# A change to a kernel

A Trainium2 kernel in Tile. Each change is traced through the code before it is run; then its result is given, and at the end why.

## The inputs

From the reference program:

~~~python
D_MODEL = 1024
BATCH = 1
SEQ = 512
DEPTH = 1
N_MEM = 256
BLOCK = 128
FOX_HEADS = 8
FOX_HD = 64
SWA_HEADS = 8
SWA_KV_HEADS = 2
SWA_HD = 64
WINDOW = 128
MEM_HEADS = 4
MEM_HD = 128
N_BRANCH = 3
PEER_HEADS = 8
N_KEYS = 128
N_EXPERTS = N_KEYS * N_KEYS
PEER_QD = 256
PEER_TOPK = 16
PEER_CHUNK = 128
EPS = 1e-6
NEG_INF = -1e30
FOX_W = FOX_HEADS * FOX_HD
SWA_W = SWA_HEADS * SWA_HD
SWA_KV_W = SWA_KV_HEADS * SWA_HD
MEM_W = MEM_HEADS * MEM_HD
IN_WIDTHS = (FOX_W, FOX_W, FOX_W, FOX_HEADS, SWA_W, SWA_KV_W, SWA_KV_W, MEM_W, N_BRANCH * D_MODEL)
IN_COLS = 3 * FOX_W + FOX_HEADS + SWA_W + 2 * SWA_KV_W + MEM_W + N_BRANCH * D_MODEL
kernel_name = 'hybrid_fox_swa_mem_peer_block'
_drawn_inputs = setup_inputs
def setup_inputs(seed: int = 0) -> dict:
    key = jax.random.key(seed)
    ks = jax.random.split(key, 25)
    L = DEPTH
    D = D_MODEL
    def nrm(k, shape, scale):
        return scale * jax.random.normal(k, shape, jnp.float32)
    return {
        'x': nrm(ks[0], (BATCH, SEQ, D), 1.0),
        'mem': nrm(ks[1], (BATCH, N_MEM, D), 1.0),
        'norm1_g': 1.0 + nrm(ks[2], (L, D), 0.02),
        'w_in': nrm(ks[3], (L, D, IN_COLS), D ** -0.5),
        'b_gate': nrm(ks[4], (L, N_BRANCH * D), 0.02),
        'b_forget': 2.0 + nrm(ks[5], (L, FOX_HEADS), 0.5),
        'fox_q_g': 1.0 + nrm(ks[6], (L, FOX_HD), 0.02),
        'fox_k_g': 1.0 + nrm(ks[7], (L, FOX_HD), 0.02),
        'swa_q_g': 1.0 + nrm(ks[8], (L, SWA_HD), 0.02),
        'swa_k_g': 1.0 + nrm(ks[9], (L, SWA_HD), 0.02),
        'swa_sinks': nrm(ks[10], (L, SWA_HEADS), 0.5),
        'mem_norm_g': 1.0 + nrm(ks[11], (L, D), 0.02),
        'w_mem_kv': nrm(ks[12], (L, D, 2 * MEM_W), D ** -0.5),
        'mem_q_g': 1.0 + nrm(ks[13], (L, MEM_HD), 0.02),
        'mem_k_g': 1.0 + nrm(ks[14], (L, MEM_HD), 0.02),
        'w_fox_o': nrm(ks[15], (L, FOX_W, D), FOX_W ** -0.5),
        'w_swa_o': nrm(ks[16], (L, SWA_W, D), SWA_W ** -0.5),
        'w_mem_o': nrm(ks[17], (L, MEM_W, D), MEM_W ** -0.5),
        'w_out': nrm(ks[18], (L, D, D), D ** -0.5),
        'norm2_g': 1.0 + nrm(ks[19], (L, D), 0.02),
        'w_peer_q': nrm(ks[20], (L, D, PEER_HEADS * PEER_QD), D ** -0.5),
        'peer_keys1': nrm(ks[21], (L, PEER_HEADS, N_KEYS, PEER_QD // 2), (PEER_QD // 2) ** -0.5),
        'peer_keys2': nrm(ks[22], (L, PEER_HEADS, N_KEYS, PEER_QD // 2), (PEER_QD // 2) ** -0.5),
        'peer_u': nrm(ks[23], (L, N_EXPERTS, D), D ** -0.5),
        'peer_v': nrm(ks[24], (L, N_EXPERTS, D), (PEER_HEADS * PEER_TOPK) ** -0.5),
    }
def setup_inputs(seed=0):
    import zlib
    import numpy as np
    out = dict(_drawn_inputs(seed))
    spreads = {}
    factors = {'norm1_g': 6.286,
     'b_gate': 8.0,
     'fox_q_g': 8.0,
     'fox_k_g': 8.0,
     'swa_q_g': 8.0,
     'swa_k_g': 8.0,
     'swa_sinks': 105.589,
     'mem_norm_g': 8.0,
     'mem_q_g': 8.0,
     'mem_k_g': 8.0,
     'norm2_g': 47.834}
    for name, (base, spread) in spreads.items():
        noise = np.random.default_rng([zlib.crc32(name.encode()), seed]).standard_normal(out[name].shape)
        drawn = base * np.exp(spread * noise) if base else spread * noise
        out[name] = jnp.asarray(drawn.astype(out[name].dtype))
    for name, factor in factors.items():
        out[name] = (out[name] * factor).astype(out[name].dtype)
    return out
~~~

## The kernel

This version passes the check below. Parts that the changes do not touch are left out, as marked.

~~~python
from contextlib import ExitStack
import concourse.bass as bass
import concourse.tile as tile
from concourse import mybir
from concourse._compat import with_exitstack
F32 = mybir.dt.float32
F32R = mybir.dt.float32r
BF16 = mybir.dt.bfloat16
I32 = mybir.dt.int32
U32 = mybir.dt.uint32
AF = mybir.ActivationFunctionType
OP = mybir.AluOpType
AX = mybir.AxisListType
S, D, NB, KC = 512, 1024, 4, 8
NMEM = 256
EPS = 1e-6
TOPK = 16
PH = 8
NK = 128
NJ = PH * TOPK
NC = 64
GROUPS = ((0,), (1, 2, 3))
BIG = 3
DENSE = (2, 3)
ND = len(DENSE)
TD = 128 * ND
FIRST_U, COVER, DURING, AFTER = 8, 24, 25, 0
KEPT = FIRST_U + COVER
SPILT = (128 - KEPT) // 2
AMONG, UNWEIGHED = 1.0, 14
LAG = FIRST_U + COVER + DURING + AFTER
GA_LATE = 6
URING = 6
VFAR = 3
PLAIN_ROWS, V_EARLY = 12, 5
GQ_AT, GQ_PARTS = 1, 4
RAW_MORE = 5
STEPS_U = 4
SPARE, STEPS_N = 4, 0.8
AHD = 3
GSPLIT = 4
GT = 4
TG = 16
GK = 8
WSLOT = 4 * 264
AHEAD, ROWS_IN, MORE = 4, 5, 2
LATER = 400
PACE = {"search": 9.0, "choose": 8.0, "rows": 3.5}
EARLY_ROWS, PER_ROW = 176, 4.6
@with_exitstack
def tile_block(ctx: ExitStack, tc: tile.TileContext, t: dict, out: bass.AP):
    nc = tc.nc
    V, A, PE, G = nc.vector, nc.scalar, nc.tensor, nc.gpsimd
    consts = ctx.enter_context(tc.tile_pool(name="consts", bufs=1))
    big = ctx.enter_context(tc.tile_pool(name="big", bufs=1))
    small = ctx.enter_context(tc.tile_pool(name="small", bufs=4))
    psum = ctx.enter_context(tc.tile_pool(name="psum", bufs=2, space=bass.MemoryType.PSUM))
    dram = ctx.enter_context(tc.tile_pool(name="dram", bufs=1, space=bass.MemoryType.DRAM))
    wp = ctx.enter_context(tc.tile_pool(name="wp", bufs=3))
    ep = ctx.enter_context(tc.tile_pool(name="ep", bufs=1, side="right"))
    BANKS = {"mm": 2, "tg": 1, "tp": 2, "sc": 2, "acc": 1}
    def bank(tag):
        return psum.tile([128, 512], F32, tag=tag, name=tag, bufs=BANKS[tag])
    side, credit, inside, pace = [iter(())], [0.0], [False], ["search"]
    def pump(part=1.0):
        if inside[0]:
            return
        inside[0] = True
        credit[0] += part * PACE[pace[0]]
        while credit[0] > 0:
            if pace[0] == "search":
                cost = next(side[0], None)
            else:
                with tc.high_priority(-LATER):
                    cost = next(side[0], None)
            if cost is None:
                credit[0] = 0.0
                break
            credit[0] -= cost
        inside[0] = False
    due, share = [0.0], [0.0]
    early, loads = [], [0]
    def load_raw(src, n):
        loads[0] += 1
        pool = early[0] if early and loads[0] % (RAW_MORE + 3) >= 3 else wp
        raw = pool.tile([128, WSLOT], F32, tag="raw", name="raw")
        fill(raw, src, n)
        return raw
    def fill(raw, src, n):
        if len(src.shape) == 3:
            nc.sync.dma_start(raw[:, :n].rearrange("p (c w) -> p c w", c=src.shape[0]), src.rearrange("c p w -> p c w"))
        else:
            nc.sync.dma_start(raw[:, :n], src)
    def load(src, n, w, fetch=None):
        pump()
        raw = (fetch or load_raw)(src, n * w)
        hi = wp.tile([128, WSLOT], F32R, tag="whi", name="whi")
        A.copy(hi[:, :n * w], raw[:, :n * w])
        return raw[:, :n * w], hi[:, :n * w], n, src.shape[0] if len(src.shape) == 3 else 1
    def rest(loaded, pool):
        raw, hi, n, c = loaded
        w = raw.shape[1]
        lo = wp.tile([128, WSLOT], F32R, tag="wlo", name="wlo")[:, :w]
        due[0] += pool
        if due[0] >= 1.0:
            due[0] -= 1.0
            G.tensor_tensor(lo, raw, hi.bitcast(F32), op=OP.subtract)
        else:
            V.tensor_sub(lo, raw, hi.bitcast(F32))
        if c > 1:
            return [x.rearrange("p (c n w) -> p n c w", c=c, n=n) for x in (hi, lo)]
        return [x.rearrange("p (n w) -> p n w", n=n) for x in (hi, lo)]
    def load_split(src, n, w, pool=None, fetch=None):
        return rest(load(src, n, w, fetch), share[0] if pool is None else pool)
    def split(hi, lo, src):
        A.copy(hi, src)
        V.tensor_sub(lo, src, hi.bitcast(F32))
    def mm3(ps, l, r, first=True, last=True):
        (lh, ll), (rh, rl) = l, r
        PE.matmul(ps, lh, rh, start=first, stop=False)
        PE.matmul(ps, lh, rl, start=False, stop=False)
        PE.matmul(ps, ll, rh, start=False, stop=last)
    def small_f(n, tag, bufs=None):
        return small.tile([128, n], F32, tag=tag, name=tag, **({"bufs": bufs} if bufs else {}))
    def wide(tag, nb, dt=F32):
        slot = big.tile([128, (1 if tag == "mg0" else BIG) * D], dt, tag=tag, name=tag)
        return slot[:, :nb * D]
    def by_token(x):
        return x.rearrange("p (b d) -> p b d", d=D)
    def by_k(x):
        return x.rearrange("p (k s) -> p k s", k=KC)
    def chunks(x):
        return [x[:, k] for k in range(x.shape[1])]
    def pair(nb):
        return [by_k(wide(tag, nb, F32R)) for tag in ("hhi", "hlo")]
    xg = by_token(wide("mg0", 1))
    cst = consts.tile([128, 5, 128], F32, name="cst")
    for hf in range(2):
# ... lines 139 to 141 left out
    gcol = consts.tile([128, 46], F32, name="gcol")
    nc.sync.dma_start(gcol, t["g_cols"])
    g1, g2, gm = gcol[:, 0:8], gcol[:, 8:16], gcol[:, 16:24]
    g_fq, g_fk, g_sq, g_sk, g_mq, g_mk = (gcol[:, 24 + i:25 + i] for i in range(6))
    eps = consts.tile([128, 24], F32, name="eps")
    V.memset(eps, EPS)
    mhalf = consts.tile([128, 24], F32, name="mhalf")
    V.memset(mhalf, -0.5)
    def rsqrt_mean(ss, n, size):
        v = small.tile([128, 24], F32, tag="rsv", name="rsv")[:, :n]
        y = small.tile([128, 24], F32, tag="rsy", name="rsy")[:, :n]
        V.scalar_tensor_tensor(v, ss, 1.0 / size, eps[:, :n], op0=OP.mult, op1=OP.add)
        G.tensor_tensor(y, v, mhalf[:, :n], op=OP.pow)
        return y
    def squares(x, dst):
        junk = big.tile([128, D], BF16, tag="junk", name="junk")
        A.activation(junk[:, :x.shape[1]], x, AF.Square, accum_out=dst)
    def new_sums(parts):
        return small.tile([128, BIG, 4], F32, tag="sums", name="sums", bufs=2)[:, :, :parts]
    def factors(sums, nb):
        ss = small_f(BIG, "rss", 2)[:, :nb]
        V.reduce_sum(ss, sums[:, :nb], axis=AX.X)
        return rsqrt_mean(ss, nb, D)
    def diagonals(r, nb):
        dg = small.tile([128, BIG, 128], F32, tag="dg", name="dg", bufs=1)
        for b in range(nb):
            A.activation(dg[:, b], ident, AF.Copy, scale=r[:, b:b + 1])
        return dg
    def turn(xs, g, hi, lo, dg=None, tags=("tp", "sc")):
        w = 128 * len(xs)
        for dc in range(KC):
            ps = bank(tags[dc % len(tags)])
            for b, x in enumerate(xs):
                dst, src = ps[:, b * 128:(b + 1) * 128], x[:, dc * 128:(dc + 1) * 128]
                if dg is None:
                    PE.transpose(dst, src, ident)
                else:
                    PE.matmul(dst, src, dg[:, b], start=True, stop=True)
            A.activation(hi[dc], ps[:, :w], AF.Copy, scale=g[:, dc:dc + 1])
            if lo:
                V.scalar_tensor_tensor(lo[dc], ps[:, :w], g[:, dc:dc + 1], hi[dc].bitcast(F32),
                                       op0=OP.mult, op1=OP.subtract)
    def norm_t(xs, sums, g, hi, lo, tags=("tp", "sc")):
        turn(xs, g, hi, lo, diagonals(factors(sums, len(xs)), len(xs)), tags)
    xsum = new_sums(2)
    for hf in range(2):
        squares(xg[:, 0, hf * 512:(hf + 1) * 512], xsum[:, 0, hf:hf + 1])
    first_w = [load_raw(t["w_skvf"][half], 4 * 264) for half in range(2)]
    nc.sync.dma_start(cst[:, 1:], t["c_mats"][:, 1:])
    pre = ExitStack()
    pp = pre.enter_context(tc.tile_pool(name="pp", bufs=2))
    hT = [chunks(by_k(x)) for x in (ep.tile([128, D], F32R, tag="own", name="own"),
                                    pp.tile([128, D], F32R, name="ownlo", bufs=1))]
    norm_t([xg[:, 0]], xsum, g1, *hT)
    identb = consts.tile([128, 128], BF16, name="identb")
    V.tensor_copy(identb, ident)
    hb = consts.tile([128, 24], F32, name="hb")
    nc.sync.dma_start(hb, t["b_gate_cols"])
    hbh = consts.tile([128, 24], F32, name="hbh")
# ... lines 201 to 204 left out
    grow = consts.tile([128, 16], F32, name="grow")
    rows = t["g_rows"]
    nc.sync.dma_start(grow, bass.AP(tensor=rows.tensor, offset=rows.offset, ap=[[0, 128], [1, 16]]))
    b_forget, sinks = grow[:, 0:8], grow[:, 8:16]
    causb = consts.tile([128, 128], BF16, name="causb")
    V.tensor_copy(causb, caus)
    nsink = consts.tile([128, 8], F32, name="nsink")
    V.tensor_scalar(nsink, sinks, -1.0, None, op0=OP.mult)
    distb = pp.tile([128, 256], BF16, name="distb", bufs=1)
    slope = pp.tile([128, 8, 128], BF16, name="slope", bufs=1)
    raw = wp.tile([128, WSLOT], F32, tag="raw", name="raw")
    nc.sync.dma_start(raw[:, :256], t["c_dist"])
    V.tensor_copy(distb, raw[:, :256])
    for h in range(8):
        A.mul(slope[:, h], ident, 2.0 ** -(h + 1))
    def gemm_nat(lhs, src, n, nb, use, more=None, fetch=None):
        w = [load_split(src[half], 4, n, fetch=fetch) for half in range(2)]
        for b in range(nb):
            ps = bank("mm")[:, :n]
            tok = slice(b * 128, (b + 1) * 128)
            for dc in range(KC):
                wh, wl = (x[:, dc % 4] for x in w[dc // 4])
                mm3(ps, (lhs[0][dc][:, tok], lhs[1][dc][:, tok]), (wh, wl), dc == 0, dc == KC - 1 and not more)
            if more:
                PE.matmul(ps, ones, more, start=False, stop=True)
            use(b, ps)
    def gemm_plain(lhs, src, n, use, fetch):
        ps = bank("mm")[:, :n]
        for half in range(2):
            pump()
            raw = fetch(src[half], 4 * n)
            if len(src[half].shape) == 3:
                w = raw[:, :4 * n].rearrange("p (c k w) -> p k c w", c=src[half].shape[0], k=4)
            else:
                w = raw[:, :4 * n].rearrange("p (k w) -> p k w", k=4)
            for k in range(4):
                dc = 4 * half + k
                PE.matmul(ps, lhs[dc], w[:, k], start=dc == 0, stop=dc == KC - 1)
        use(0, ps)
    def halves(two):
        return two[:, :, :512], two[:, :, 512:]
    def gemm_tr(h, src):
        w = load_split(src, 8, 128)
        ps = bank("mm")[:, :h[0][0].shape[1]]
        for dc in range(KC):
            mm3(ps, (w[0][:, dc], w[1][:, dc]), (h[0][dc], h[1][dc]), dc == 0, dc == KC - 1)
        return ps
    def heads(lhs, src, nb, nh, hd, pad=0, n=None, also=None, fetch=None):
        z = pp.tile([128, BIG, 4 * 66], F32, tag="qn", name="qn")
        z = z[:, :nb, :nh * (hd + pad)].rearrange("p b (h d) -> p b h d", h=nh)
        ss = small_f(BIG * 4, "hss")[:, :nb * nh]
        def use(b, ps):
            A.copy(z[:, b, :, :hd], ps[:, :nh * hd].rearrange("p (h d) -> p h d", h=nh))
            sq = pp.tile([128, 256], F32, tag="sq", name="sq")[:, :nh * hd]
            A.square(sq, ps[:, :nh * hd])
            V.reduce_sum(ss[:, b * nh:b * nh + nh], sq.rearrange("p (h d) -> p h d", h=nh), axis=AX.X)
            if also:
                also(b, ps)
        gemm_nat(lhs, src, n or nh * hd, nb, use, fetch=fetch)
        r = rsqrt_mean(ss, nb * nh, hd)
        for b in range(nb):
            if nb < BIG:
                V.tensor_mul(z[:, b, :, :hd], z[:, b, :, :hd],
                             r[:, b * nh:b * nh + nh, None].to_broadcast([128, nh, hd]))
                continue
            for h in range(nh):
                A.activation(z[:, b, h, :hd], z[:, b, h, :hd], AF.Copy, scale=r[:, b * nh + h:b * nh + h + 1])
        return z
    def tr_heads(dst, qn, g, pieces):
        nb = qn.shape[1]
        w = 128 * nb
        per = 512 // w
        for n, i0 in enumerate(range(0, len(pieces), per)):
            ps = bank(("tg", "tp")[n % 2])
            some = pieces[i0:i0 + per]
            k = some[0](0).shape[1]
            for i, f in enumerate(some):
                for b in range(nb):
                    PE.transpose(ps[:k, i * w + b * 128:i * w + (b + 1) * 128], f(b), ident)
            A.activation(dst[:k, i0:i0 + len(some)], ps[:k, :len(some) * w].rearrange("p (i s) -> p i s", s=w),
                         AF.Copy, scale=g[:k])
    def p_t(p, tiles):
        ps = bank("tp")
        for i in range(tiles):
            PE.transpose(ps[:, i * 128:(i + 1) * 128], p[:, i * 128:(i + 1) * 128], ident)
        pT = pp.tile([128, 512], F32, tag="pT", name="pT")
        A.copy(pT[:, :tiles * 128], ps[:, :tiles * 128])
        return pT
    def new_p():
        return pp.tile([128, 512], F32, tag="p", name="p")
    def new_oT(g):
        return tuple(pp.tile([128, 4, BIG * 128], F32R, tag=n, name=n, bufs=1)[:, :, :128 * len(GROUPS[g])]
                     for n in ("ohi", "olo"))
    def finish(oT, po, den, nh, hd, i0, lb):
        w = nh * hd
        V.reciprocal(den, den)
        o = pp.tile([128, 512], F32, tag="o", name="o", bufs=1)
        V.tensor_mul(o[:, :w].rearrange("p (h d) -> p h d", h=nh), po[:, :w].rearrange("p (h d) -> p h d", h=nh),
                     den[:, :, None].to_broadcast([128, nh, hd]))
        ps = bank("tp")
        for i in range(w // 128):
            PE.transpose(ps[:, i * 128:(i + 1) * 128], o[:, i * 128:(i + 1) * 128], ident)
        dst = slice(i0, i0 + w // 128), slice(lb * 128, (lb + 1) * 128)
        split(oT[0][:, dst[0], dst[1]], oT[1][:, dst[0], dst[1]], ps[:, :w].rearrange("p (u t) -> p u t", t=128))
    sv = pp.tile([128, NB, 128], F32, name="sv", bufs=1)
    skT = pp.tile([128, 1, S], F32, name="skT", bufs=1)
    xf = consts.tile([128, NB, 8], F32, name="xf")
    cum = consts.tile([128, NB, 8], F32, name="cum")
    def skvf(g, hT):
        bl = GROUPS[g]
        nb = len(bl)
        bs = slice(bl[0], bl[0] + nb)
        def also(b, ps):
            A.copy(sv[:, bl[b]], ps[:, 128:256])
            V.tensor_add(xf[:, bl[b]], ps[:, 256:264], b_forget)
        skn = heads(hT, t["w_skvf"], nb, 2, 64, n=264, also=also, fetch=(lambda src, n: first_w.pop(0)) if g == 0 else None)
        tr_heads(skT[:, :, bl[0] * 128:(bl[0] + nb) * 128], skn, g_sk,
                 [lambda b: skn[:, b].rearrange("p h d -> p (h d)")])
        ab = small.tile([128, BIG, 8], F32, tag="ab", name="ab", bufs=2)[:, :nb]
        A.activation(ab, xf[:, bs], AF.Abs)
        A.activation(ab, ab, AF.Exp, scale=-1.0)
        A.activation(ab, ab, AF.Ln, bias=1.0)
        V.scalar_tensor_tensor(xf[:, bs], xf[:, bs], 0.0, ab, op0=OP.min, op1=OP.subtract)
        ps = bank("tg")
        for i, b in enumerate(bl):
            for j in range(b):
                PE.matmul(ps[:, i * 8:i * 8 + 8], ones, xf[:, j], start=j == 0, stop=False)
            PE.matmul(ps[:, i * 8:i * 8 + 8], tri, xf[:, b], start=b == 0, stop=True)
        V.tensor_copy(cum[:, bs].rearrange("p b h -> p (b h)"), ps[:, :nb * 8])
    def memory():
        mx = by_token(wide("mg1", 2))
        for b in range(2):
            nc.sync.dma_start(mx[:, b], t["mem"][b * 128:(b + 1) * 128])
        mT = [chunks(big.tile([128, BIG * D], F32R, tag=tag, name="mT")[:, :KC * NMEM].rearrange(
# ... lines 339 to 348 left out
    mkT = pp.tile([128, 4, NMEM], F32, name="mkT", bufs=1)
    mv = pp.tile([128, 2, 512], F32, name="mv", bufs=1)
    fkT, fv = {}, {}
    def new_q(g):
        return pp.tile([128, 4, BIG * 128], F32, tag="qT", name="qT", bufs=1)[:, :, :128 * len(GROUPS[g])]
    def fox_qkv(g, c, hT):
# ... lines 355 to 357 left out
        if g == 0:
            fkT[c] = pp.tile([128, 4, S], F32, tag="kT", name="kT")
            fv[c] = pp.tile([128, NB, 256], F32, tag="v", name="v")
# ... lines 361 to 390 left out
    def window_q(g, hT):
        qT = new_q(g)
        qs = [heads(hT, t["w_nat"][6 + c], len(GROUPS[g]), 4, 64) for c in range(2)]
        for c, qn in enumerate(qs):
            tr_heads(qT[:, 2 * c:2 * c + 2], qn, g_sq,
                     [lambda b, i=i: qn[:, b, 2 * i:2 * i + 2, :].rearrange("p h d -> p (h d)") for i in range(2)])
        return qT
# ... lines 398 to 427 left out
    def memory_q(g, hT):
        qT = new_q(g)
        qs = [heads(hT, t["w_nat"][8 + c], len(GROUPS[g]), 2, 128) for c in range(2)]
        for c, qn in enumerate(qs):
            tr_heads(qT[:, 2 * c:2 * c + 2], qn, g_mq, [lambda b, h=h: qn[:, b, h, :] for h in range(2)])
        return qT
# ... lines 434 to 454 left out
    def new_g(w):
        return pp.tile([128, BIG * 128], F32, tag="g", name="g", bufs=KC)[:, :w]
    def gates(g, i, hT, ccs=range(4)):
        gs = []
        for cc in ccs:
            c0 = 8 * i + 2 * cc
            if len(GROUPS[g]) == 1:
                bias = pp.tile([128, 256], F32, tag="sq", name="bias")
# ... lines 463 to 474 left out
        def gated(dst, g, ps):
            if i == 0:
                V.scalar_tensor_tensor(dst, g, 1.0, ps, op0=OP.add, op1=OP.mult)
            else:
                V.scalar_tensor_tensor(g, g, 1.0, ps, op0=OP.add, op1=OP.mult)
                V.tensor_add(dst, dst, g)
# ... lines 481 to 495 left out
    def mixers(g, hT):
# ... lines 497 to 520 left out
        mT = [by_k(ep.tile([128, D], F32, tag="own", name="own"))] if nb == 1 else pair(nb)
        if nb == 1:
            for q in range(2):
                ps = bank("tp")
                for i in range(4):
                    PE.transpose(ps[:, i * 128:(i + 1) * 128], merged[:, (4 * q + i) * 128:(4 * q + i + 1) * 128], ident)
                ps, dst = ps.rearrange("p (k s) -> p k s", k=4), slice(4 * q, 4 * q + 4)
                A.activation(mT[0][:, dst], ps, AF.Copy, scale=0.5)
        else:
            for ct, src in enumerate(chunks(by_k(merged))):
                A.activation(mT[0][:, ct], src, AF.Copy, scale=0.5)
                V.scalar_tensor_tensor(mT[1][:, ct], src, 0.5, mT[0][:, ct].bitcast(F32),
                                       op0=OP.mult, op1=OP.subtract)
        mT = [chunks(x) for x in mT]
        x1, sums = by_token(wide(f"mg{g}", nb)), new_sums(4)
        for c in range(4):
            xs = [new_g(256) for _ in range(nb)]
            cols = slice(c * 256, c * 256 + 256)
            for lb, b in enumerate(GROUPS[g]):
                nc.sync.dma_start(xs[lb], t["x"][b * 128:(b + 1) * 128, cols])
            def use(b, ps):
                V.tensor_add(x1[:, b, cols], xs[b], ps)
                squares(x1[:, b, cols], sums[:, b, c:c + 1])
            if nb == 1:
                gemm_plain(mT[0], t["w_out"][c], 256, use, load_raw)
            else:
                gemm_nat(mT, t["w_out"][c], 256, nb, use)
        return x1, sums
    x1, gate, acts, eidx, chosen, h2n = {}, {}, {}, {}, {}, {}
    rstd = ep.tile([128, NB], F32, name="rstd")
    for b in (0, 1):
        eidx[b] = ep.tile([128, NJ], I32, name=f"eidx{b}")
        acts[b] = ep.tile([128, NJ], F32, name=f"acts{b}")
    gates_of = [ep.tile([128, len(bl), TOPK, PH], F32, name=f"gate{g}") for g, bl in enumerate(GROUPS)]
    for g, bl in enumerate(GROUPS):
        for i, b in enumerate(bl):
            gate[b] = gates_of[g][:, i].rearrange("p s h -> p (s h)")
            if b in DENSE:
                chosen[b] = [ep.tile([128, NJ], F32, name=f"e{i}_{b}") for i in (1, 2)]
    class Found:
        def __init__(self, pool, nb):
            self.ids = [pool.tile([128, nb, PH, TOPK], U32, name=f"ids{i}") for i in range(2)]
            self.best = pool.tile([128, nb, PH, TOPK], F32, name="best")
            self.pos = pool.tile([128, nb, PH, TOPK], U32, name="pos")
    ROWS = ((0, 1, 16, 0), (1, 3, 8, 16), (4, 4, 4, 40), (8, 8, 1, 56))
    def search(qq, h2T, f, nb, fetch=None):
        def top16(v, i, src, n):
            tmp = qq.tile([128, 128], F32, tag="tmp", name="tmp")
            V.max(v[:, 0:8], src)
            V.max_index(i[:, 0:8], v[:, 0:8], src)
            V.match_replace(tmp[:, :n], v[:, 0:8], src, -3.0e38)
            V.max(v[:, 8:16], tmp[:, :n])
            V.max_index(i[:, 8:16], v[:, 8:16], tmp[:, :n])
        pairs = {}
        def candidates(v12):
            cand = qq.tile([128, nb, NC], F32, tag="cand", name="cand")
            for i0, ni, nj, c0 in ROWS:
                G.tensor_tensor(cand[:, :, c0:c0 + ni * nj].rearrange("p b (i j) -> p b i j", j=nj),
                                v12[:, :, 0, i0:i0 + ni, None].to_broadcast([128, nb, ni, nj]),
                                v12[:, :, 1, None, :nj].to_broadcast([128, nb, ni, nj]), op=OP.add)
            return cand
        def top_pairs(h):
            if h not in pairs:
                return
            cand = pairs.pop(h)
            for b in range(nb):
                top16(f.best[:, b, h], f.pos[:, b, h], cand[:, b], NC)
                yield 1.2
        def scores(h):
            s = []
            keys = qq.tile([128, 2, NK], F32, tag="keys", name="keys")
            nc.sync.dma_start(keys, t["keysT"][:, 2 * h:2 * h + 2])
            qp = qq.tile([128, 2, 128 * nb], F32, tag="qp", name="qp")
            if nb == 1:
                q = qq.tile([128, 256], F32, tag="q", name="q")
                gemm_plain(h2T, halves(t["w_pq"][2 * h:2 * h + 2]), 256, lambda b, ps: A.copy(q, ps), fetch)
                ps = bank("tg")
                for half in range(2):
                    PE.transpose(ps[:, half * 128:(half + 1) * 128], q[:, half * 128:(half + 1) * 128], ident)
                A.copy(qp.rearrange("p i s -> p (i s)"), ps[:, :256])
            else:
                for half in range(2):
                    A.copy(qp[:, half], gemm_tr(h2T, t["w_pq"][2 * h + half]))
            for half in range(2):
                ps = bank("sc")
                for b in range(nb):
                    PE.matmul(ps[:, b * 128:(b + 1) * 128], qp[:, half, b * 128:(b + 1) * 128], keys[:, half],
                              start=True, stop=True)
                sc = qq.tile([128, nb, NK], F32, tag="s", name="s", bufs=2 * (deep + 1))
                A.copy(sc.rearrange("p b k -> p (b k)"), ps[:, :128 * nb])
                s.append(sc)
            return s
        deep = 1 if nb == 1 else 2
        ready = [scores(h) for h in range(deep)]
        for h in range(PH):
            s = ready.pop(0)
            if h + deep < PH:
                ready.append(scores(h + deep))
            v12 = qq.tile([128, nb, 2, TOPK], F32, tag="v12", name="v12")
            for b in range(nb):
                for half in range(2):
                    top16(v12[:, b, half], f.ids[half][:, b, h], s[half][:, b], NK)
                    yield 1.6
            yield from top_pairs(h - 1)
            pairs[h] = candidates(v12)
        yield from top_pairs(PH - 1)
    def weigh(pool, f, g):
        nb = len(GROUPS[g])
        ex = pool.tile([128, nb, PH, TOPK], F32, name="ex")
        V.tensor_sub(ex, f.best, f.best[:, :, :, 0:1].to_broadcast([128, nb, PH, TOPK]))
        for b in range(nb):
            bf = ex[:, b].rearrange("p h s -> p (h s)")
            A.activation(bf, bf, AF.Exp, scale=rstd[:, GROUPS[g][b]:GROUPS[g][b] + 1])
        yield 0.4
        den = small.tile([128, BIG * PH], F32, tag="gden", name="gden", bufs=1)[:, :nb * PH]
        dv = den.rearrange("p (b h) -> p b h", b=nb)
        V.reduce_sum(dv, ex, axis=AX.X)
# ... lines 638 to 642 left out
    def iota_of(pool):
        x = pool.tile([128, TOPK * NJ // 2], F32, name="iota_k")
        nc.sync.dma_start(x, t["c_iota_k"])
        return x.bitcast(BF16).rearrange("p (k s) -> p k s", k=TOPK)
    def choose(bp, f, lb, iota_k, dst):
        def new(tag, dt=F32):
            return bp.tile([128, PH, TOPK], dt, tag=tag, name=tag)
        sh, p3, p2, ri, rj = new("sh", U32), new("p3"), new("p2"), new("ri"), new("rj")
        V.tensor_scalar(sh, f.pos[:, lb], 3, None, op0=OP.logical_shift_right)
        V.tensor_scalar(p3, sh, -1.0, 0.0, op0=OP.add, op1=OP.max)
        V.tensor_scalar(sh, f.pos[:, lb], 2, None, op0=OP.logical_shift_right)
        V.tensor_copy(p2, f.pos[:, lb])
        yield 0.6
        V.scalar_tensor_tensor(p3, sh, -6.0, p3, op0=OP.add, op1=OP.max)
        V.scalar_tensor_tensor(ri, p2, -48.0, p3, op0=OP.add, op1=OP.max)
        yield 0.4
        V.tensor_scalar(rj, ri, 4.0, 24.0, op0=OP.mult, op1=OP.add)
        V.tensor_scalar(p3, ri, 8.0, 8.0, op0=OP.mult, op1=OP.add)
        V.scalar_tensor_tensor(rj, ri, 16.0, rj, op0=OP.mult, op1=OP.min)
        yield 0.6
        V.scalar_tensor_tensor(rj, ri, 48.0, rj, op0=OP.add, op1=OP.min)
        V.tensor_tensor(rj, rj, p3, op=OP.min)
        V.tensor_sub(rj, p2, rj)
        for i, r in enumerate((ri, rj)):
            yield 0.6
            rb = bp.tile([128, TOPK, PH], BF16, tag="rb", name="rb")
            V.tensor_copy(rb, r.rearrange("p h s -> p s h"))
            idb = bp.tile([128, TOPK, PH], BF16, tag="idb", name="idb")
            V.tensor_copy(idb, f.ids[i][:, lb].rearrange("p h k -> p k h"))
            hot = bp.tile([128, TOPK, TOPK, PH], BF16, tag="hot", name="hot")
            hv = hot.rearrange("p k s h -> p k (s h)")
            V.tensor_tensor(hv, rb.rearrange("p s h -> p (s h)")[:, None, :].to_broadcast([128, TOPK, NJ]),
                            iota_k, op=OP.is_equal)
            yield 1.6
            V.tensor_tensor(hot, hot, idb[:, :, None, :].to_broadcast([128, TOPK, TOPK, PH]), op=OP.mult)
            yield 1.4
            for n in (8, 4, 2):
                V.tensor_add(hv[:, :n], hv[:, :n], hv[:, n:2 * n])
            V.tensor_add(dst[i], hv[:, 0], hv[:, 1])
            yield 1.4
    def numbers_of(pool, f, lb, b, iota_k):
        g2r = pool.tile([128, D], F32, name="g2r")
        row = t["g2_row"]
        nc.sync.dma_start(g2r, bass.AP(tensor=row.tensor, offset=row.offset, ap=[[0, 128], [1, D]]))
        e = [pool.tile([128, NJ], F32, tag=f"e{i}", name=f"e{i}") for i in range(2)]
        yield from choose(pool, f, lb, iota_k, e)
        V.scalar_tensor_tensor(e[0], e[0], float(NK), e[1], op0=OP.mult, op1=OP.add)
        V.tensor_copy(eidx[b], e[0])
        if b == 0:
            h2n[0] = h2n[1] = ep.tile([128, D], F32, tag="own", name="own")
        V.scalar_tensor_tensor(h2n[b], x1[b], rstd[:, b:b + 1], g2r, op0=OP.mult, op1=OP.mult)
        yield 1.3
    JOBS = [(b, tab, j) for b in (0, 1) for tab in "uv" for j in range(NJ)]
    known, issued, done, ahead, flying, rpool = [2 * NJ], [0], [0], [AHEAD], {}, []
    def step(apart=False):
        while issued[0] < min(known[0], done[0] + ahead[0] + 1):
            n = issued[0]
            issued[0] += 1
            b, tab, j = JOBS[n]
            if ahead[0] > AHEAD and n % (ROWS_IN + MORE) >= ROWS_IN:
                r = wp.tile([128, WSLOT], F32, tag="raw", name="row")[:, :D]
            else:
                r = rpool[0].tile([128, D], F32, tag="row", name="row", bufs=ROWS_IN)
            G.indirect_dma_start(out=r, out_offset=None, in_=t["peer_" + tab],
                                 in_offset=bass.IndirectOffsetOnAxis(ap=eidx[b][:, j:j + 1], axis=0))
            flying[n] = r
        n = done[0]
        done[0] += 1
        b, tab, j = JOBS[n]
        r, c = flying.pop(n), slice(j, j + 1)
        if tab == "u":
            scr = big.tile([128, D], BF16, tag="junk", name="scr")
            tc.keep_in_program_order(
                V.scalar_tensor_tensor(scr, r, 1.0, h2n[b], op0=OP.mult, op1=OP.mult, accum_out=acts[b][:, c]))
            if j == NJ - 1:
                A.activation(acts[b], acts[b], AF.Gelu)
                V.tensor_mul(acts[b], acts[b], gate[b])
        elif apart:
            A.activation(r, r, AF.Copy, scale=acts[b][:, c])
            G.tensor_tensor(x1[b], x1[b], r, op=OP.add)
        else:
            tc.keep_in_program_order(
                V.scalar_tensor_tensor(x1[b], r, acts[b][:, c], x1[b], op0=OP.mult, op1=OP.add))
    def beside():
        kept = ExitStack()
        f = Found(kept.enter_context(tc.tile_pool(name="ia", bufs=1, side="right")), 1)
        with tc.tile_pool(name="qa", bufs=2, side="right") as qq:
            h2T = chunks(qq.tile([128, KC, 128], F32, name="aT", bufs=1))
            turn([x1[0]], g2, h2T, None)
            V.tensor_copy(rstd[:, 0:1], factors(sums, 1))
            yield 0.0
            lent, turns = by_token(wide("mg1", BIG)), [0]
            def fetch(src, n):
                i = turns[0] % (BIG + 1)
                turns[0] += 1
                raw = lent[:, i] if i < BIG else qq.tile([128, D], F32, tag="raw", name="raw", bufs=1)
                fill(raw, src, n)
                return raw
            yield from search(qq, h2T, f, 1, fetch)
        pace[0] = "choose"
        share[0] = 0.0
        with tc.tile_pool(name="ca", bufs=1, side="right") as pool:
            iota_k = iota_of(pool)
            yield from weigh(pool, f, 0)
            yield from numbers_of(pool, f, 0, 0, iota_k)
        kept.close()
        pace[0], share[0] = "rows", 0.0
        credit[0] += 20.0
        rpool.append(ctx.enter_context(tc.tile_pool(name="rows", bufs=1, side="right")))
        while done[0] < EARLY_ROWS:
            step()
            yield 1.4
    later = []
    def get_x():
        xg, xsum = by_token(wide("mg1", BIG)), new_sums(1)
        for lb, b in enumerate(GROUPS[1]):
            nc.sync.dma_start(xg[:, lb], t["x"][b * 128:(b + 1) * 128])
            squares(xg[:, lb], xsum[:, lb])
        hT = [chunks(x) for x in pair(BIG)]
        norm_t([xg[:, b] for b in range(BIG)], xsum, g1, *hT)
        later.append(hT)
    with tc.tile_pool(name="ra", bufs=RAW_MORE, side="right") as ra:
        early.append(ra)
        xb, sums = mixers(0, hT)
        early.pop()
    x1[0] = xb[:, 0]
    hT, = later
    side[0] = beside()
    next(side[0])
    share[0] = 0.5
    xb, sums = mixers(1, hT)
    side[0] = iter(())
    for lb, b in enumerate(GROUPS[1]):
        x1[b] = xb[:, lb]
    pre.close()
    dp = ctx.enter_context(tc.tile_pool(name="dp", bufs=2))
    build = ExitStack()
    found = build.enter_context(tc.tile_pool(name="ib", bufs=1))
    gq, acc, late, v_raw, u_raw = {}, {}, [], {}, {}
    soon = dp.tile([128, LAG + 1 - GA_LATE, TD], F32, name="ga", bufs=1)
    def ga(k):
        s = k % (LAG + 1)
        return soon[:, s] if s <= LAG - GA_LATE else late[0][:, s - (LAG + 1 - GA_LATE)]
    def fetch_u(k):
        if not FIRST_U <= k < NK:
            return
        s = (k - FIRST_U) % URING
        if s % BIG == 0 or not u_ring[s // BIG]:
            if k - FIRST_U < URING:
                u_ring[s // BIG] = by_token(wide(("hhi", "hlo")[s // BIG], BIG))
        u_raw[k] = u_ring[s // BIG][:, s % BIG]
        nc.sync.dma_start(u_raw[k], t["uT"][k])
    u_ring, u_next = [None, None], [FIRST_U]
    def fetch_u_to(k):
        while u_next[0] <= min(k, NK - 1):
            fetch_u(u_next[0])
            u_next[0] += 1
    def dense_u(k):
        if k < FIRST_U:
            w = load_raw(t["uT"][k], D)[:, :D]
        else:
            fetch_u_to(k + URING - 1)
            w = u_raw.pop(k)
        w = w.rearrange("p (n w) -> p n w", n=KC)
        yield
        ps = bank("mm")
        for dc in range(KC):
            PE.matmul(ps[:, :TD], w[:, dc], h2f[dc], start=dc == 0, stop=dc == KC - 1)
            yield
        A.activation(ga(k), ps[:, :TD], AF.Gelu)
    f = Found(found, BIG)
    h2T = [chunks(x) for x in pair(BIG)]
    h2f = chunks(dp.tile([128, KC, TD], F32, name="h2f", bufs=1))
    k_u, share[0] = 0, 0.0
    with tc.tile_pool(name="qb", bufs=2) as qq:
        turn([x1[b] for b in GROUPS[1]], g2, *h2T)
        spent, dg, credit[0] = 0.0, None, 0.0
        for cost in search(qq, h2T, f, BIG):
            spent += cost
            if dg is None and spent > 12.0:
                V.tensor_copy(rstd[:, 1:NB], factors(sums, BIG))
                dg = diagonals(rstd[:, 2:NB], ND)
                turn([x1[b] for b in DENSE], g2, h2f, None, dg)
            credit[0] += cost
            while credit[0] >= PER_ROW and NJ <= done[0] < known[0]:
                credit[0] -= PER_ROW
                with tc.high_priority(-LATER):
                    step(apart=True)
            if k_u < FIRST_U and spent > 104.0 / FIRST_U * (k_u + 1):
                list(dense_u(k_u))
                k_u += 1
    assert k_u == FIRST_U, (k_u, spent)
    cp = build.enter_context(tc.tile_pool(name="cp", bufs=1))
    ctx.enter_context(tc.manual_schedule(engines={mybir.EngineType.Pool, mybir.EngineType.DVE, mybir.EngineType.PE}))
    gd = [dram.tile([128, 128 // TG, NK * TG], F32, name=f"gd{i}") for i in range(ND)]
    slots, sides, stage = {}, {}, {}
    numbers = bank("tg")[:, :NK]
    V.tensor_copy(numbers, iota)
    iota_k = iota_of(cp)
    def turn_block(i):
        ps = bank("acc")
        b = DENSE[i]
        for k, src in enumerate((*chosen[b], gate[b])):
            PE.transpose(ps[:, k * 128:(k + 1) * 128], src, ident)
        eT = sp.tile([128, 3, 128], F32, tag="eT", name="eT", bufs=2)
        A.copy(eT.rearrange("p a b -> p (a b)"), ps[:, :384])
        slots[i] = eT
    def tokens(n):
        i, q = divmod(n, 128 // GT)
        return i, q * GT, slice(q * GT, (q + 1) * GT)
    def build_sides(n):
        i, _, ts = tokens(n)
        eT = slots[i]
        o = sp.tile([128, 2, GT, NK], F32, tag="o", name="o", bufs=AHD + 1)
        V.tensor_tensor(o, numbers[:, None, None, :].to_broadcast([128, 2, GT, NK]),
                        eT[:, :2, ts, None].to_broadcast([128, 2, GT, NK]), op=OP.is_equal)
        for u in range(GT):
            A.activation(o[:, 0, u], o[:, 0, u], AF.Copy, scale=eT[:, 2, ts.start + u:ts.start + u + 1])
        sides[n] = o
    def spread(n):
        i, t0, _ = tokens(n)
        o = sides.pop(n)
        if t0 % TG == 0:
            stage[0] = [wp.tile([128, WSLOT], F32, tag=tag, name="st")[:, :SPILT * TG].rearrange(
                "p (k t) -> p k t", t=TG) for tag in ("whi", "wlo")]
        ps = bank(("sc", "tp")[n % 2]).rearrange("p (t k) -> p t k", t=4)
        for u in range(GT):
            PE.matmul(ps[:, u], o[:, 1, u], o[:, 0, u], start=True, stop=True)
        c = t0 % TG
        kept = soon[:, :KEPT, i * 128 + t0:i * 128 + t0 + GT]
        V.tensor_mul(kept, ps[:, :, :KEPT].rearrange("p t k -> p k t"), kept)
        for hf in range(2):
            k0 = KEPT + hf * SPILT
            A.copy(stage[0][hf][:, :, c:c + GT], ps[:, :, k0:k0 + SPILT].rearrange("p t k -> p k t"))
        if c + GT == TG:
            for hf in range(2):
# ... lines 879 to 881 left out
    def get_gates(k, part):
        k -= k % GK
        if not KEPT <= k < NK or not 0 <= part < GQ_PARTS:
            return
        if part == 0:
            gq["raw"] = gp[0].tile([128, ND, 128 // TG, GK * TG], F32, tag="gq", name="gq")
            gq[k] = gq["raw"].rearrange("p i g (k t) -> p (i g) k t", k=GK)
        n = ND * (128 // TG) // GQ_PARTS
        i, g = divmod(part * n, 128 // TG)
        nc.sync.dma_start(gq["raw"][:, i, g:g + n], gd[i][:, g:g + n, k * TG:(k + GK) * TG])
    def fetch_v(k):
        if k < NK:
            pool, n = (gp[0], 1) if k % SPARE == SPARE - 1 else (wp, None)
            tag = "last" if n else "raw"
            raw = pool.tile([128, D if n else WSLOT], F32, tag=tag, name=tag, **({"bufs": n} if n else {}))
            v_raw[k] = raw[:, :D]
            nc.sync.dma_start(v_raw[k], t["peer_v"][k * NK:(k + 1) * NK])
    def operands(k):
        fetch_v(k + VFAR)
        get_gates(k + GK, k % GK - GQ_AT)
        raw, a = v_raw.pop(k), ga(k)
# ... lines 903 to 906 left out
        ah = gp[0].tile([128, TD], F32R, tag="ah", name="ah")
        al = gp[0].tile([128, TD], F32R, tag="al", name="al")
        A.copy(ah, a)
        hi = wp.tile([128, WSLOT], F32R, tag="whi", name="whi")[:, :D]
        A.copy(hi, raw)
        w = [x[:, 0] for x in rest((raw, hi, 1, 1), 0.0)]
        V.tensor_sub(al, a, ah.bitcast(F32))
        return w, ah, al
    def dense_v(k, w, ah, al):
        if k == 0:
            tags = ["tp", "tp", "sc", "sc"]
            for i in range(ND):
                for hf in range(2):
                    acc[i, hf] = bank(tags.pop())
        for i in range(ND):
            tok = slice(i * 128, i * 128 + 128)
            for hf in range(2):
                d = slice(hf * 512, hf * 512 + 512)
                mm3(acc[i, hf], (ah[:, tok], al[:, tok]), (w[0][:, d], w[1][:, d]), k == 0, k == NK - 1)
    NBAT = ND * 128 // GT
    PER = 128 // GT
# ... lines 928 to 933 left out
    credit[0] = 0.0
    for job in (*(choose(cp, f, lb, iota_k, chosen[DENSE[lb - 1]]) for lb in (1, 2)), numbers_of(cp, f, 0, 1, iota_k)):
        for cost in job:
# ... lines 937 to 940 left out
    known[0] = len(JOBS)
    build.close()
    lp = ctx.enter_context(tc.tile_pool(name="late", bufs=1))
    late.append(lp.tile([128, GA_LATE, TD], F32, name="late"))
    spreading = ExitStack()
    sp = spreading.enter_context(tc.tile_pool(name="sp", bufs=1))
# ... lines 947 to 950 left out
    credit[0] = 0.0
# ... lines 952 to 977 left out
    gp = [ctx.enter_context(tc.tile_pool(name="gp", bufs=2))]
# ... lines 979 to 997 left out
def _layout(i):
    import numpy as np
    i = {k: np.ascontiguousarray(v) for k, v in i.items()}
    f = np.float32
    def chunks(w, width):
        k, n = w.shape
        return np.ascontiguousarray(
            w.reshape(k // 128, 128, n // width, width).transpose(2, 1, 0, 3)).reshape(n // width, 128, -1)
    def halves(w, width):
        return np.stack([chunks(w[:512], width), chunks(w[512:], width)], axis=1)
# ... lines 1008 to 1032 left out
    def col(v, n):
        return np.concatenate([v] * n + [np.ones(128 - n * len(v), f)])[:, None]
# ... lines 1035 to 1049 left out
    def words(v):
        half = (v.astype(f).view(np.uint32) >> 16).astype(np.uint16)
        return np.tile(half.view(f)[None], (128, 1))
# ... lines 1053 to 1055 left out
def kernel(**inputs):
# ... lines 1057 to 1061 left out
    for name, a in _layout(inputs).items():
        arrays[f"in_{name}_dram"] = a
        aps[name] = nc.dram_tensor(f"in_{name}_dram", a.shape, mybir.dt.from_np(a.dtype), kind="ExternalInput").ap()
    res = nc.dram_tensor("out_0_dram", (S, D), F32, kind="ExternalOutput").ap()
# ... lines 1066 to 1070 left out
~~~

## The check

Each version is built for the chip and then run in the instruction-level simulator with its race detector on. The run must end, and the outputs must be finite and agree with the reference within bounds. A version can fail by a data race, a semaphore race, a deadlock, NaN or inf, wrong values, a read of memory that it has not written, or a refusal by the build. The simulator fills memory that was never written with NaN and refuses most reads of bytes that still belong to an earlier tile. Tile gives a tile its slot at its first write; tiles of one tag take their slots in the order in which the code first writes them, while other ready work may be reordered; a deadlock over slots is found when the kernel is built. The race detector takes semaphore waits and drains, with what follows from them, as order. Queue order serves between TensorE's matmuls and transposes, except in the row-tile case below; on another engine it does not order a compute instruction's write after an earlier compute instruction's read, whatever the distance. It also counts as data races, when nothing orders them, two engines on one PSUM bank and 32-partition quadrant, reads included; two matmuls from different row tiles of one tiling mode into one bank and quadrant; and two Pool instructions in which different Q7 cores both read or both write the same 16 partitions, the cores being counted from each operand's start partition. A wait on an engine's compute instruction covers its earlier compute instructions. Most reads of SBUF or PSUM bytes last written under another tensor's name are refused, padding included.

## Change 1, to the kernel above

~~~diff
--- before.py
+++ after.py
@@ -46,7 +46,7 @@
 AHEAD, ROWS_IN, MORE = 4, 5, 2
 LATER = 400
 PACE = {"search": 9.0, "choose": 8.0, "rows": 3.5}
-EARLY_ROWS, PER_ROW = 176, 4.6
+EARLY_ROWS, PER_ROW, PER_SUM = 176, 4.4, 6.2
 @with_exitstack
 def tile_block(ctx: ExitStack, tc: tile.TileContext, t: dict, out: bass.AP):
     nc = tc.nc
@@ -248,6 +248,13 @@
         ps = bank("mm")[:, :h[0][0].shape[1]]
         for dc in range(KC):
             mm3(ps, (w[0][:, dc], w[1][:, dc]), (h[0][dc], h[1][dc]), dc == 0, dc == KC - 1)
+        return ps
+    def plain_tr(h, src, fetch):
+        pump()
+        w = fetch(src, D)[:, :D].rearrange("p (n w) -> p n w", n=KC)
+        ps = bank("mm")[:, :h[0].shape[1]]
+        for dc in range(KC):
+            PE.matmul(ps, w[:, dc], h[dc], start=dc == 0, stop=dc == KC - 1)
         return ps
     def heads(lhs, src, nb, nh, hd, pad=0, n=None, also=None, fetch=None):
         z = pp.tile([128, BIG, 4 * 66], F32, tag="qn", name="qn")
@@ -600,7 +607,7 @@
                 A.copy(qp.rearrange("p i s -> p (i s)"), ps[:, :256])
             else:
                 for half in range(2):
-                    A.copy(qp[:, half], gemm_tr(h2T, t["w_pq"][2 * h + half]))
+                    A.copy(qp[:, half], plain_tr(h2T, t["w_pq"][2 * h + half], fetch))
             for half in range(2):
                 ps = bank("sc")
                 for b in range(nb):
@@ -718,8 +725,12 @@
                 A.activation(acts[b], acts[b], AF.Gelu)
                 V.tensor_mul(acts[b], acts[b], gate[b])
         elif apart:
-            A.activation(r, r, AF.Copy, scale=acts[b][:, c])
-            G.tensor_tensor(x1[b], x1[b], r, op=OP.add)
+            if not summed:
+                summed.append(ep.tile([128, D], F32, tag="own", name="own"))
+                A.activation(summed[0], r, AF.Copy, scale=acts[b][:, c])
+            else:
+                A.activation(r, r, AF.Copy, scale=acts[b][:, c])
+                G.tensor_tensor(summed[0], summed[0], r, op=OP.add)
         else:
             tc.keep_in_program_order(
                 V.scalar_tensor_tensor(x1[b], r, acts[b][:, c], x1[b], op0=OP.mult, op1=OP.add))
@@ -752,7 +763,7 @@
         while done[0] < EARLY_ROWS:
             step()
             yield 1.4
-    later = []
+    later, summed = [], []
     def get_x():
         xg, xsum = by_token(wide("mg1", BIG)), new_sums(1)
         for lb, b in enumerate(GROUPS[1]):
@@ -811,13 +822,19 @@
             yield
         A.activation(ga(k), ps[:, :TD], AF.Gelu)
     f = Found(found, BIG)
-    h2T = [chunks(x) for x in pair(BIG)]
+    h2T = chunks(by_k(wide("hhi", BIG)))
     h2f = chunks(dp.tile([128, KC, TD], F32, name="h2f", bufs=1))
     k_u, share[0] = 0, 0.0
     with tc.tile_pool(name="qb", bufs=2) as qq:
-        turn([x1[b] for b in GROUPS[1]], g2, *h2T)
-        spent, dg, credit[0] = 0.0, None, 0.0
-        for cost in search(qq, h2T, f, BIG):
+        turn([x1[b] for b in GROUPS[1]], g2, h2T, None)
+        turns = [0]
+        def fetch(src, n):
+            turns[0] += 1
+            raw = wp.tile([128, WSLOT], F32, tag=("whi", "wlo")[turns[0] % 2], name="raw")
+            fill(raw, src, n)
+            return raw
+        spent, dg, credit[0], sums_due = 0.0, None, 0.0, 0.0
+        for cost in search(qq, h2T, f, BIG, fetch):
             spent += cost
             if dg is None and spent > 12.0:
                 V.tensor_copy(rstd[:, 1:NB], factors(sums, BIG))
@@ -827,11 +844,18 @@
             while credit[0] >= PER_ROW and NJ <= done[0] < known[0]:
                 credit[0] -= PER_ROW
                 with tc.high_priority(-LATER):
+                    step()
+            sums_due += cost
+            while sums_due >= PER_SUM and NJ <= done[0] < known[0]:
+                sums_due -= PER_SUM
+                with tc.high_priority(-LATER):
                     step(apart=True)
             if k_u < FIRST_U and spent > 104.0 / FIRST_U * (k_u + 1):
                 list(dense_u(k_u))
                 k_u += 1
     assert k_u == FIRST_U, (k_u, spent)
+    if summed:
+        V.tensor_add(x1[0], x1[0], summed[0])
     cp = build.enter_context(tc.tile_pool(name="cp", bufs=1))
     ctx.enter_context(tc.manual_schedule(engines={mybir.EngineType.Pool, mybir.EngineType.DVE, mybir.EngineType.PE}))
     gd = [dram.tile([128, 128 // TG, NK * TG], F32, name=f"gd{i}") for i in range(ND)]
~~~

### Trace

1. The diff, hunk by hunk.
 - Constants: `PER_ROW` goes from 4.6 to 4.4 and `PER_SUM = 6.2` is new.
 - `plain_tr`: one fp32 matmul chain of 8 into an `mm` bank, with weights straight from `fetch`.
 - `scores`: the `nb == 3` path calls `plain_tr` in place of `gemm_tr`.
 - `step(apart=True)`: products go into `summed[0]`, a new `ep` tile of tag `own`, shape [128, 1024] F32, instead of into `x1[0]`.
 - `summed` list: created beside `later`.
 - Search set-up: `h2T` becomes one F32 tile on `hhi`. `fetch` fills `whi`/`wlo` slots in turn. `sums_due` is new.
 - Search loop: some rows go through `step()`, others through `step(apart=True)`. Afterwards `V.tensor_add(x1[0], x1[0], summed[0])`.

2. `plain_tr`, shapes. `fetch(src, D)` fills `raw[:, :1024]` of a 1056-wide slot, and only `[:, :D]` is read, as 8 × 128. `h[0].shape[1]` is 384 = `TD` plus one block, which is `BIG*128`, so `ps` uses 384 of the bank's 512 fp32. `start` is at dc 0 and `stop` at dc 7. Both operands are F32 in SBUF and the output is in PSUM, which is legal.

3. Who writes `h2T` first? `turn([...], g2, h2T, None)` writes `hi[dc]` for dc 0..7, each [128, 384], that is 3072 columns of `wide("hhi", 3)`. With `lo` None the `bitcast` line is skipped. The ring `u_ring` takes `hhi` and `hlo` only from k = 8, after the search, as new tiles that wait for releases. Each byte has a writer under its own name.

4. Is the weight ring in conflict? `turns` gives `wlo`, `whi`, `wlo`, and so on, three slots each. Every such tile is read by 8 matmuls and then is free. The search no longer uses `whi`/`wlo` otherwise, and `dense_u(k<8)` uses `raw`. Two weights per head for 16 loads make no hold, because each chain needs only its own tile and an `mm` bank.

5. Does `pump()` in `plain_tr` disturb the counts? `side[0]` is `iter(())`, so `next` gives None and `credit[0]` becomes 0. `load` inside `gemm_tr` did the same. `sums_due` is a separate number and is never reset.

6. Count the apart steps. One head costs 3·2·1.6 = 9.6 plus 3·1.2 = 3.6 for its pairs, and eight heads come to 105.6. The first apart step comes when `sums_due` reaches 6.4, the fourth yield of head 0. In all 105.6 / 6.2 gives 17. With `EARLY_ROWS` = 176, `done` begins near 176. The `step()` calls add at most 24, so `done` ends near 217, below `known` = 256. The condition `NJ <= done[0]` therefore holds if the side work of `mixers(1)` got as far as 128 rows. The printed lines do not show that total, since `mixers` is partly left out, but `EARLY_ROWS` aims at 176.

7. Rows 176..216 are jobs (0, "v", 48..88), so `b` is 0. In the apart branch `acts[0]` was completed by the Gelu and multiply at j = 127 of table u. The scale is a [128, 1] column. `A.activation(summed[0], r, ...)` writes all 1024 columns before the Pool adds read them. Arithmetically, x1[0] + Σ is split into two sums and joined by the final `tensor_add`, so the values would be right.

8. Whose slot does `summed[0]` take? `ep` has `bufs=1`, so tag `own` has a single slot. Its holders in order of first write are: the group 0 `hT` hi, then `mT` of `mixers(0)`, then the tile made by `h2n[0] = h2n[1] = ep.tile([128, D], F32, tag="own", name="own")`, then `summed[0]`. The question is whether the third is finished when the fourth is first written.

9. Look for the later accesses of the third. The assignment is under `if b == 0`, and it sets `h2n[1]` to the same tile. After the search, `numbers_of(cp, f, 0, 1, iota_k)` runs with b = 1, makes no new `own` tile, and executes `V.scalar_tensor_tensor(h2n[b], x1[b], ...)`, a write of that tile. Then `known[0] = len(JOBS)` opens jobs 256 and on, whose u steps read `h2n[1]` in `V.scalar_tensor_tensor(scr, r, 1.0, h2n[b], ...)`, 128 of them. So the `h2n` tile has accessors that the code writes after every use of `summed[0]`.

10. Consequence for the slot. A tile's release depends on all its accessors, so the `own` slot is free for `summed[0]` only after job (1, "u", 127) has run. Could the scheduler simply put the apart work off until then? Test it against the row ring. `r` comes from `rpool[0]` with tag `row` and `bufs=ROWS_IN` = 5 (`ahead[0]` is `AHEAD`, so no row goes to `wp` here). The first apart row is held by the activation that writes `summed[0]`. Each later apart row is held until its `G.tensor_tensor(summed[0], summed[0], r)` has run, which needs the same slot. After five apart rows, of 17, all five `row` slots are held. The next gathers have no slot, and rows of one tag are first written in code order, so the gathers into tag `row` for jobs 256 and on never get theirs.

11. The cycle: `summed[0]` first write → release of `h2n` → b = 1 u steps → later rows of tag `row` → release of the five held rows → Pool adds into `summed[0]` → `summed[0]` first write. A second tie points the same way: the b = 1 u multiplies are in the `manual_schedule` region, which lists DVE, and so keep their written place behind the b = 0 v updates that need those later rows.

12. Would it instead be a read of another tile's bytes? That would need the slot handed over before `h2n`'s last accessor, and the release does not allow it. The previous version had no fourth holder: the apart sum went into `x1[b]`, so sharing the tile between `h2n[0]` and `h2n[1]` was harmless there.

13. Remaining place: `x1[0]` is updated by DVE `step()` calls and by the final DVE add. They are a chain through the same tile and Tile's semaphores cover them. `if summed:` skips the add only when no apart step occurred. No space growth arises, since `own` already has this size.

14. Weighing. The weights, shapes and arithmetic close. The one fault is the `own` slot requested while its holder is still to be written and read as `h2n[1]`. It holds on every schedule once five apart steps occur. The only escape is that the side work had done fewer than 128 rows, which the unprinted lines leave open but the constant makes unlikely. The forecast is a slot deadlock, found when the kernel is built.

Verdict before the run: it deadlocks (chance of passing: 5 in 100).

### Result

The version deadlocked.

~~~text
DeadlockException: Deadlock detected!
Tile own_8074 (needed by I-8075, InstActivation from kernel.py::730) is waiting for a slot of tag 'own' (without tag= or offset=, a tile's tag is its name) of pool 'ep' (bufs=1); all of that tag's slots are held by own_3109.
Tile row_8330 (needed by I-8333, InstDMACopy from kernel.py::713) is waiting for a slot of tag 'row' (without tag= or offset=, a tile's tag is its name) of pool 'rows' (bufs=5); all of that tag's slots are held by row_7048, row_7091, row_8088, row_8204, row_8268.
If the tiles on a line above must be live at the same time, raise bufs= for their tag or give some of them another tag.
  line 1090, in kernel: with _tile.TileContext(nc, schedule_with_timeline_sim=True) as tc:
~~~

## Trying a fix

Steps 8 to 10 found it: own_8074 is `summed[0]`, written at I-8075; own_3109 is the shared `h2n` tile; row_8330 waits behind five held `row` tiles. The sum needs a slot whose holder ends earlier; `hlo`, no longer used by `h2T`, provides it until the `u_ring` tile.

~~~diff
--- before.py
+++ after.py
@@ -727,5 +727,5 @@
         elif apart:
             if not summed:
-                summed.append(ep.tile([128, D], F32, tag="own", name="own"))
+                summed.append(wide("hlo", 1))
                 A.activation(summed[0], r, AF.Copy, scale=acts[b][:, c])
             else:
~~~

The `hlo` holders of group 1's mixers end before the search, and the sum's last reader is the add after the loop, before any `uT` fetch on `hlo`. So no holder waits on later rows, and no space is added. The remaining risks are a left-out user of `hlo`, and a fault in the new weight path or summing that the deadlock hid; both look small. Chance of passing: 87 in 100.

The patched version passed the check.

The pass confirms that with `summed[0]` on `hlo` the kernel builds and its values agree with the reference; it was not run on a chip. The patch cures the fault for the check, keeps both sums and adds no space. The message does not say which tile own_3109 is; but tiles of one tag are first written in code order and in the printed lines the `h2n` tile is the last `own` tile before `summed[0]`, so it is the holder. That group 1's `hlo` holders end before the search rested partly on left-out lines. A tag of its own in `ep` would also remove the wait, if 4 KiB more per partition is free; this was not tried.

## Why change 1 failed

The rule is the message's own: a tile waits while its tag's slots are held. The code supplies the lifetimes: `ep` has `bufs=1`, and the tile shared as `h2n[1]` is still to be written by `numbers_of` and read by 128 `u` jobs. Before the change the apart sum went into `x1[0]`, so nothing asked for the `own` slot in between and the sharing was harmless.

On a chip. The build stops while the instructions are being ordered, so no program exists and nothing reaches a chip.

The trace in hindsight. The forecast was right. Steps 8 to 10 decided it, and step 11 closed the cycle; the message names both tags with those bufs.

Recounted: 9.6 + 3.6 = 13.2 per head, 105.6 in all, 17 apart steps and at most 24 plain ones; from a start at 176 they reach at most row 216, so they lie within v 48 to 88.

Step 6 rested on the partly left-out `mixers` for 128 finished rows. The failing run settles that doubt, since the waiting activation exists only if an apart step was taken. The failing run stopped in the build and could not test steps 7 and 13 on values; the patched version passed with the same arithmetic, which bears them out, though its sum lies in `hlo` and not in `own`.

To carry over. When a change adds a tile to a tag with one slot, list that tag's tiles in order of first write and find the last access in code of each earlier holder, aliases such as `h2n[1]` included. If that access waits on the new tile's first write, directly or through its users, a slot that they hold or a kept program order, the slots deadlock.
